# A change to a kernel

A Trainium2 kernel in raw Bass. Each change is traced through the code before it is run; then its result is given, and at the end why.

## The inputs

From the reference program:

~~~python
D_MODEL = 1024
BATCH = 1
SEQ = 512
DEPTH = 1
N_MEM = 256
D_MIX = D_MODEL
D_HYENA = D_MIX // 2
HYENA_GROUPS = 8
HYENA_ORDER = 2
D_MLSTM = D_MIX - D_HYENA
MLSTM_HEADS = 4
MLSTM_HEAD_DIM = D_MLSTM // MLSTM_HEADS
MLSTM_CHUNK = 64
FILTER_BANDS = 16
FILTER_EMB = 1 + 2 * FILTER_BANDS
FILTER_HIDDEN = 64
FILTER_DIRS = 2
FILTER_CH = HYENA_ORDER * FILTER_DIRS * D_HYENA
FILTER_OUT_SCALE = 0.05
DECAY_TARGET = 1e-2
SHORT_DECAY_PCT = 0.3
LONG_DECAY_PCT = 1.5
XATTN_HEADS = 4
XATTN_HEAD_DIM = D_MODEL // XATTN_HEADS
D_FF = 4 * D_MODEL
EPS = 1e-6
HY_COLS = (HYENA_ORDER + 1) * D_HYENA
ML_QK_COLS = 2 * D_MLSTM
ML_GATE_COLS = 4 * MLSTM_HEADS
D_IN_PROJ = HY_COLS + ML_QK_COLS + 2 * D_MLSTM + ML_GATE_COLS
CHUNK = 64
CONV_WIDTH = D_MODEL
CONV_GROUPS = 16
CONV_K = 3
LRU_WIDTH = D_MODEL
LRU_HEADS = 16
LRU_HEAD_DIM = LRU_WIDTH // LRU_HEADS
LRU_CONV_K = 4
LRU_C = 8.0
D_FF_2 = ((-(-8 * D_MODEL // 3)) + 255) // 256 * 256
RMS_EPS = 1e-6
def setup_inputs(seed=0):
    out = dict(first_inputs(seed))
    for name, value in second_inputs(seed + 1).items():
        if name != "x":
            out[name + "_2"] = value
    return out
def setup_inputs(seed=0):
    import zlib
    import numpy as np
    out = dict(_drawn_inputs(seed))
    spreads = {}
    factors = {'hy_filt_freq1': 8.0,
     'hy_filt_freq2': 8.0,
     'hy_norm_g': 4.124,
     'ml_conv_b': 4.245,
     'ml_norm_g': 3.862,
     'norm_x_g': 8.0,
     'norm_mem_g': 8.0,
     'norm_ff_g': 2.793,
     'lru_ba_2': 24.096,
     'lru_bx_2': 8.0,
     'gate_bias_2': 8.0,
     'ln2_g_2': 4.804}
    for name, (base, spread) in spreads.items():
        noise = np.random.default_rng([zlib.crc32(name.encode()), seed]).standard_normal(out[name].shape)
        drawn = base * np.exp(spread * noise) if base else spread * noise
        out[name] = jnp.asarray(drawn.astype(out[name].dtype))
    for name, factor in factors.items():
        out[name] = (out[name] * factor).astype(out[name].dtype)
    return out
~~~

## The kernel

This version passes the check below. Parts that the changes do not touch are left out, as marked.

~~~python
import math
from contextlib import ExitStack
import numpy as np
import concourse.bass as bass
from concourse import mybir
F32 = mybir.dt.float32
F32R = mybir.dt.float32r
ALU = mybir.AluOpType
ACT = mybir.ActivationFunctionType
AX = mybir.AxisListType
P = 128
T = 512
TT = T // P
# ... lines 14 to 16 left out
MEM = 256
EPS = 1e-6
RING = 4
# ... lines 20 to 37 left out
NEAR, FAR, NEAR_KEPT = S_HY + 1, S_HY + 4, S_HY + 5
# ... lines 39 to 54 left out
BLOCKS = N_Z * KT
BLOCKS_FIRST = 2 * KT
FFN_CHUNKS = (8, 8, 6)
COLUMNS = (("mix_g", 8), ("tc0", 12), ("tc1", 12), ("tc2", 12), ("tcb", 12), ("qc0", 8), ("qc1", 8), ("qc2", 8),
# ... lines 59 to 65 stand in the diff
    COL[_name] = _n
    _n += _w
NCOL = 304
assert _n <= NCOL
KB = 1024
SBUF0 = 16512
def blocks_after(step):
    return BLOCKS_FIRST + (BLOCKS - BLOCKS_FIRST) * (step + 1) // STEPS
# ... lines 74 to 77 left out
        self.eng, self.sem, self.n, self.off = eng, sem, 0, 0
    def add(self, ins):
        ins.then_inc(self.sem, 1)
        self.n += 1
    def sync(self):
        self.eng.wait_ge(self.sem, self.off + self.n)
# ... lines 84 to 101 left out
def build(nc, A, out):
    ctx = ExitStack()
    with ctx:
        def at(name, cols, offset, dt=F32):
            return nc.alloc_sbuf_tensor_at("m_" + name, [P, cols], dt, offset=SBUF0 + offset)
        def sem(name):
            return ctx.enter_context(nc.semaphore(name))
# ... lines 109 to 116 left out
        YM = at("YM", 4 * T, 32 * KB, F32R)
        x_in = at("x_in", KT * T, 136 * KB + 128)
        sqx = at("sqx", KT * T, 96 * KB)
# ... lines 120 to 132 stand in the diff
        gate_sum = at("gate_sum", 2 * T, 184 * KB + 128)
        Hc = at("Hc", 2 * TT * T, 152 * KB + 128)
        Hs = at("Hs", 2 * TT * T, 168 * KB + 128)
# ... lines 136 to 159 left out
        skip = at("skip", 2 * T, 120 * KB)
# ... lines 161 to 163 left out
        memf = at("memf", KT * MEM, 56 * KB)
        mem_sq = at("mem_sq", KT * MEM, 48 * KB)
# ... lines 166 to 193 left out
        const = at("const", NCOL + 4 * P, small + 256)
        sums = at("sums", 16, small + 256 + (NCOL + 4 * P) * 4)
        ident = const[:, NCOL:NCOL + P]
        ones = const[:, NCOL + P:NCOL + 2 * P]
        tri = [const[:, NCOL + 2 * P:NCOL + 3 * P], const[:, NCOL + 3 * P:NCOL + 4 * P]]
        rstd = at("rstd", T, small + 7712)
        s0 = at("s0", T, small + 9760)
        s1 = at("s1", T, small + 11808)
        ex = [s0, s1, at("ex2", T, 116 * KB), at("ex3", T, 118 * KB)]
        acc = at("acc", T, small + 13856)
        misc = at("misc", 80, small + 15904)
        def col(name, k=0, rows=P):
            return const[0:rows, COL[name] + k:COL[name] + k + 1]
        def dcol(name, k):
            return const[:, bass.ds(k + COL[name], 1)]
        ps = ctx.enter_context(nc.psum_tensor("ps", [P, 8, T], F32))
# ... lines 210 to 220 left out
        def f(ap):
            return ap.bitcast(F32)
# ... lines 223 to 231 left out
        ld_w3 = sem("ld_w3")
# ... lines 233 to 235 left out
        ld_skip = sem("ld_skip")
        ld_rows = [sem("ld_rows0"), sem("ld_rows1")]
        ld_kept = sem("ld_kept")
        ld_mem = sem("ld_mem")
        dchain = sem("dchain")
        achain = sem("achain")
# ... lines 242 to 248 stand in the diff
        c_inv = sem("c_inv")
        c_root = sem("c_root")
        mem_sum = sem("mem_sum")
# ... lines 252 to 257 left out
        f_sin = sem("f_sin")
        f_tap = sem("f_tap")
        f_sd = sem("f_sd")
# ... lines 261 to 278 left out
        vo_kept = sem("vo_kept")
# ... lines 280 to 321 left out
        mem_sqr = sem("mem_sqr")
# ... lines 323 to 362 left out
        def tokens_of(part):
            return slice(part * HALF, (part + 1) * HALF)
# ... lines 365 to 374 left out
        def causal(n):
            hd, d, j = step_of(n)
            return slice(0, (j + 1) * P) if d else slice(j * P, T)
        def weights(n, tt=None):
            (hd, d, j), r = step_of(n), causal(n)
            at0 = P * (10 + j * (j + 1) // 2) if d else P * (TT * j - j * (j - 1) // 2)
            if tt is None:
                return W[:, at0:at0 + r.stop - r.start]
            return W[:, at0 + tt * P - r.start:at0 + (tt + 1) * P - r.start]
# ... lines 384 to 390 stand in the diff
            return 2 * g + 1 + odd - g // 4
        def in_order(buf, q, half):
            at0 = q * T + half * HALF
# ... lines 394 to 403 left out
        def _(sp):
            def load(n, slot):
                sp.dma_start(raw[:, slot * STRIP:(slot + 1) * STRIP], A["strips"][n]).then_inc(landed[slot], 16)
            def x_pair(i):
                sp.dma_start(x_in[:, 2 * i * T:(2 * i + 2) * T].rearrange("p (k t) -> p k t", k=2),
                             A["x"][2 * i:2 * i + 2].rearrange("k p t -> p k t")).then_inc(ld_x[i], 16)
            sp.dma_start(const[:, 0:NCOL], A["const"][:, 0:NCOL]).then_inc(ld_const, 16)
# ... lines 411 to 418 left out
            sp.dma_start(memf[:], A["mem"]).then_inc(ld_mem, 16)
            full, rest = divmod(N_STRIPS - RING, RING)
            with sp.Fori(0, full) as i:
                for u in range(RING):
                    sp.wait_ge(pe_done, i * RING + u + 1)
                    sp.dma_start(raw[:, u * STRIP:(u + 1) * STRIP],
                                 A["strips"][bass.ds(i * RING + (RING + u), 1)].rearrange("a p c -> (a p) c")
# ... lines 426 to 436 left out
        def _(pool):
            def low(slot):
                for part in range(2):
                    c = slice(slot * STRIP + part * (STRIP // 2), slot * STRIP + (part + 1) * (STRIP // 2))
                    nc.gpsimd.tensor_tensor(w_lo[:, c], raw[:, c], f(w_hi[:, c]), ALU.subtract).then_inc(lo_ready, 1)
# ... lines 442 to 458 left out
            def memory_low(part):
                c = slice(part * 4 * MEM, (part + 1) * 4 * MEM)
                pool.wait_ge(mem_high, 4 * part + 4)
                nc.gpsimd.tensor_tensor(NL[:, c], memf[:, c], f(NH[:, c]), ALU.subtract).then_inc(mem_ready, 1)
            def gate_sums(k):
# ... lines 464 to 467 left out
                nc.gpsimd.tensor_tensor(second, first, second, ALU.subtract).then_inc(gates_two, 1)
            def product_low(o, j):
                pool.wait_ge(q_hi, o * (TT - 1) + j + 1)
                b = (j % 2) * 2
                nc.gpsimd.tensor_tensor(QL[:, 2 * j * T:(2 * j + 2) * T], qs[:, b * T:(b + 2) * T],
                                        f(QH[j // 2][:, b * T:(b + 2) * T]), ALU.subtract).then_inc(p_ready, 1)
            for part in range(2):
                pool.wait_ge(hi_first, part + 1)
                c = slice(part * T, (part + 1) * T)
                nc.gpsimd.tensor_tensor(w_lo[:, c], raw[:, c], f(w_hi[:, c]), ALU.subtract).then_inc(lo_ready, 1)
# ... lines 478 to 499 left out
        def _(pe):
            def three(dst, slot, k, xh, xl, first, last):
                return three_of(dst, w_hi, w_lo, slot * KT + k, xh, xl, first, last)
            def three_of(dst, hi, lo, k, xh, xl, first, last):
                c = slice(k * P, (k + 1) * P)
                pe.matmul(dst, hi[:, c], xh, start=first, stop=False)
                pe.matmul(dst, hi[:, c], xl, start=False, stop=False)
                return pe.matmul(dst, lo[:, c], xh, start=False, stop=last)
# ... lines 508 to 522 left out
                          counts=ready if u == 0 else None)
                    if u == 0 and second is not None:
                        norm(second)
            def norm(n):
# ... lines 527 to 551 stand in the diff
                if n:
                    pe.wait_ge(lo_ready, (n + 1) * 2)
                for step in range(2 * TT):
                    tt, kk = divmod(step, 2) if n else (step % TT, step // TT)
                    k = 2 * i + kk
                    if n == 0 and tt == 0:
# ... lines 558 to 565 stand in the diff
                    pe.matmul(dst, XH[:, a], w_hi[:, c], start=(k == 0), stop=False)
                    pe.matmul(dst, XL[:, a], w_hi[:, c], start=False, stop=False)
                    mm = pe.matmul(dst, XH[:, a], w_lo[:, c], start=False, stop=(k == KT - 1))
                    if step == 2 * TT - 1:
                        mm.then_inc(pe_done, 1)
                    if kk and tt in units:
                        for q in units[tt]:
                            if q == "columns":
                                x_columns()
                            elif q == "memory":
                                pe.wait_ge(f_sd, UNITS - 1)
                                pe.wait_ge(mem_sum, 1)
                                pe.matmul(ps[:, 0, 0:MEM], ones, s0[:, 0:MEM], start=True, stop=True).then_inc(norm_all, 1)
                            else:
                                unit(q)
# ... lines 581 to 586 left out
            pe.wait_ge(ld_feat, 16)
            pe.matmul(ps[0:64, 4, :], feat[0:33, T:T + 64], feat[0:33, 0:T], start=True, stop=True).then_inc(f_hid, 1)
            vo_strip(0, {})
            pe.wait_ge(f_sin, 1)
# ... lines 591 to 608 stand in the diff
                elif g == 3:
                    pe.wait_ge(n_read, 2)
                for odd in range(2):
                    if part == 0 and kt == 0:
                        pe.wait_ge(f_pair, UNITS if o else 2 * odd + 2)
                    for k in range(2):
                        u = 4 * o + 2 * odd + k
                        mm = three(ps[:, spec_bank(g, odd), :], n % RING, kt * 4 + odd * 2 + k, tap(part, 0, u),
                                   tap(part, 1, u), k == 0, k == 1)
                    mm.then_inc(pe_done if odd and g % 4 == 3 else spec_mid, 1)
                if g == 1:
                    pe.wait_ge(vo_kept, N_VO)
# ... lines 621 to 626 left out
            def transposed(bank, b):
                for tt in range(TT):
                    c = slice(b * T + tt // 2 * HALF + tt % 2, b * T + (tt // 2 + 1) * HALF, 2)
                    mm = pe.transpose(ps[:, bank, tt * P:(tt + 1) * P], cbuf[:, c], ident)
                return mm
            def z_turn(m):
# ... lines 633 to 635 left out
                else:
                    pe.wait_ge(vo_kept, N_VO)
# ... lines 638 to 652 left out
            for q, src in enumerate((gA, gE)):
                if q:
                    pe.wait_ge(g_em, 1)
                for d in range(2):
                    for tt in range(TT):
                        c = q * 32 + (d * TT + tt) * 4
                        mm = pe.transpose(ps[:, 7, c:c + 4], src[0:4, d * T + tt * P:d * T + (tt + 1) * P],
                                          ident[0:4, 0:4])
# ... lines 661 to 735 left out
            def forward(o, j):
                if o == 0 and j < 2:
                    pe.wait_ge(lo_ready, (NEAR + 1) * 2)
                    hi, lo, at0 = w_hi, w_lo, NEAR % RING * KT
# ... lines 740 to 753 left out
            def inverse(o, j):
                hi, lo = tables(j)
# ... lines 756 to 1021 left out
        def _(act):
            def high(n, slot, count):
                act.wait_ge(landed[slot], count * 16)
                c = slice(slot * STRIP, (slot + 1) * STRIP)
                if n in kept_hi:
                    act.wait_ge(pe_done, S_HY)
                    act.activation(kept_hi[n][:], raw[:, c], ACT.Copy).then_inc(hi_ready, 1)
                    return
                act.activation(w_hi[:, c], raw[:, c], ACT.Copy).then_inc(hi_ready, 1)
            def ahead(n):
                m = n + 3
                if m < N_STRIPS:
                    high(m, m % RING, m // RING + 1)
# ... lines 1035 to 1037 left out
            def root(n, dst=rstd):
                act.wait_ge(norm_inv, n + 1)
                c = slice(0, MEM if n == 0 else T)
# ... lines 1041 to 1045 left out
            def tiles_out(r, s, e, gain, dh, first=0, second=None):
                for u in range(KT):
# ... lines 1048 to 1050 left out
                    if dh is not None:
                        act.activation(tile(dh, u), tile(h, u), ACT.Copy, scale=gain(u)).then_inc(x_high, 1)
                    if u >= 2:
                        act.wait_ge(summed, 8 * r + u - 1)
                    act.activation((s0, s1)[u % 2][:], tile(h, u), ACT.Square).then_inc(squared, 1)
                    if second is not None:
                        if u:
                            act.wait_ge(summed_two, u)
                        act.activation(e1[:], tile(h, u), ACT.Square, scale=second(u)).then_inc(squared_two, 1)
# ... lines 1060 to 1066 stand in the diff
                    act.activation(tile(XH, k), tile(x_in, k), ACT.Copy, scale=col("mix_g", k)).then_inc(f_xh, 1)
            def x_squares(i):
                c = slice(2 * i * T, (2 * i + 2) * T)
# ... lines 1070 to 1075 stand in the diff
                c = slice(part * T, (part + 1) * T)
                act.activation(w_hi[:, c], raw[:, c], ACT.Copy).then_inc(hi_first, 1)
            act.wait_ge(hi_first, 2)
            act.sem_inc(hi_ready, 1)
            act.wait_ge(ld_const, 16)
# ... lines 1081 to 1087 stand in the diff
            x_highs(3)
            act.wait_ge(f_arg, 1)
            act.activation(hid[0:64, :], red[0:64, :], ACT.Sin).then_inc(f_sin, 1)
            x_squares(0)
            x_squares(1)
            high(2, 2, 1)
            x_squares(2)
# ... lines 1095 to 1114 stand in the diff
                return ps[:, bank, :].rearrange("p (h c) -> p h c", h=4)
            act.wait_ge(pe_done, S_VO + 4)
            act.wait_ge(c_root, 1)
# ... lines 1118 to 1133 stand in the diff
                               scale=misc[:, 76 + tt:77 + tt]).then_inc(vo_kept, 1)
            def spectrum(g):
                part, o, kt = spec_of(g)
# ... lines 1137 to 1139 left out
                act.activation(tile((Hc, Hs)[part], o * TT + kt), ps[:, spec_bank(g, 0), :], ACT.Copy, scale=1.0 / T
                               ).then_inc(spec_in, 1)
            def memory_highs(first, end):
                for k in range(first, end):
                    c = slice(k * MEM, (k + 1) * MEM)
                    act.wait_ge(mem_n, k + 1)
                    act.activation(NH[:, c], memf[:, c], ACT.Copy).then_inc(mem_high, 1)
# ... lines 1147 to 1169 left out
            act.activation(gX[0:4, :], gX[0:4, :], ACT.Exp, scale=-1.0).then_inc(g_exp, 1)
# ... lines 1171 to 1175 left out
            for u in range(1, N_QK):
# ... lines 1177 to 1179 left out
                if u == 3:
                    act.wait_ge(g_rows, 1)
                    act.activation(gE[0:4, :], gE[0:4, :], ACT.Exp, scale=-1.0).then_inc(g_em, 1)
                    act.dma_start(g_kept, gM[0:4, :]).then_inc(ld_kept, 16)
                elif u == 5:
# ... lines 1185 to 1187 left out
            def keep(m):
# ... lines 1189 to 1191 left out
                act.activation(tile(TM, m), ps[:, 4, :], ACT.Copy).then_inc(z_kept, 1)
# ... lines 1193 to 1253 left out
            def values_out(side):
                act.wait_ge(pe_done, V_STRIPS[4 * side + 3] + 1)
# ... lines 1256 to 1262 left out
            def product_high(o, j):
# ... lines 1264 to 1271 left out
                for part in range(2):
                    act.activation(tile(QH[1], 2 + part), ps[:, last_banks[o][part], :], ACT.Copy).then_inc(q_last, 1)
            def evens():
                act.wait_ge(i_done, 2)
                for k in range(2):
                    act.activation(tile(ftmp, k), ps[:, 4 + 2 * k, :], ACT.Copy).then_inc(i_even, 1)
            def squares_out(k):
                for tt in (k, 2 + k):
                    act.wait_ge(sq_in, 2 * k + tt // 2 + 1)
                    act.activation(tile(qs, tt), tview(0, tt), ACT.Square).then_inc(sq_out, 1)
# ... lines 1282 to 1299 left out
            act.activation(misc[:, 0:16], misc[:, 16:32], ACT.Sqrt).then_inc(n_root, 1)
# ... lines 1301 to 1313 left out
                act.activation(tile(XH, 4 + q), ps[:, (0, 1, 4, 5)[q], :], ACT.Copy, scale=col("ml_g", q)
                               ).then_inc(mix_hi, 1)
            def scaled(hd):
                for tt in range(TT):
                    c = slice((12 + hd) * T + tt * P, (12 + hd) * T + (tt + 1) * P)
                    r = misc[:, hd * TT + tt:hd * TT + tt + 1]
                    act.activation(TM[:, c], TM[:, c], ACT.Copy, scale=r).then_inc(y_scaled, 1)
# ... lines 1321 to 1343 left out
            act.activation(misc[:, 0:32], misc[:, 32:64], ACT.Sqrt).then_inc(n_root, 1)
# ... lines 1345 to 1350 left out
            for q in range(4):
                act.wait_ge(y_back, 4 + q + 1)
                b = (6, 7, 4, 5)[q]
                for half in range(2):
                    act.activation(in_order(XH, q, half), dealt(b, half), ACT.Copy, scale=col("hy_g", q)
                                   ).then_inc(mix_hi if half else achain, 1)
            tiles_out(0, S_WOUT, E_WOUT, lambda k: col("x_g", k), YH, first=1)
            root(2)
            def exps(hd):
# ... lines 1360 to 1363 left out
                for tt in range(TT):
                    c = b * TT * MEM + tt * MEM
                    act.activation(PR[:, c:c + MEM], ps[:, 6 + tt // 2, (tt % 2) * MEM:(tt % 2 + 1) * MEM],
                                   ACT.Exp, bias=misc[:, b * 16 + 4 + tt:b * 16 + 5 + tt], scale=1.0 / 16,
                                   accum_out=misc[:, b * 16 + 8 + tt:b * 16 + 9 + tt]).then_inc(s_exp, 1)
            def turned_copy(hd):
# ... lines 1370 to 1373 left out
                act.activation(PT[:, c], ps[:, 2:4, :].rearrange("p a b -> p (a b)"), ACT.Copy).then_inc(s_tcopy, 1)
# ... lines 1375 to 1394 left out
            act.activation(misc[:, 8:16], misc[:, 0:8], ACT.Exp, scale=-1.0).then_inc(sp_exp, 1)
            squares(S_FF + N_FF - 24, 4)
            act.wait_ge(gain_two, 1)
            tiles_out(2, S_FF + 56, E_FF + 56, lambda k: col("gain2", k), XH, second=lambda k: col("fin_g", k))
            def lru_turn(mt):
# ... lines 1400 to 1410 left out
                act.activation(uH[:], t2[1][:], ACT.Copy).then_inc(u_high, 1)
                act.wait_ge(a_in, mt + 1)
                act.activation(atap[:], pA[:, 2:T + 2], ACT.Copy, scale=col("ca2", mt)).then_inc(a_tap, 1)
                ahead(n + 3)
                act.wait_ge(a_full, mt + 1)
                act.activation(tile(AH, mt), yA[:], ACT.Copy).then_inc(a_high, 1)
                ahead(n + 4)
                act.wait_ge(pe_done, n + 6)
                act.activation(t2[6][:], ps[:, 5, :], ACT.Sigmoid, bias=col("ba", mt)).then_inc(achain, 1)
                act.activation(t2[7][:], ps[:, 6, :], ACT.Sigmoid, bias=col("bx", mt)).then_inc(gates_free, 1)
                ahead(n + 5)
                act.wait_ge(gates_free, mt + 1)
                act.activation(t2[8][:], t2[6][:], ACT.Exp, scale=col("rate", mt)).then_inc(lru_a, 1)
                act.activation(t2[10][:], t2[6][:], ACT.Tanh, scale=col("rate", 8 + mt)).then_inc(achain, 1)
                act.wait_ge(lru_a, mt + 1)
                act.activation(a_sq[:], t2[8][:], ACT.Square).then_inc(lru_e, 1)
# ... lines 1427 to 1434 left out
            with act.Fori(0, KT) as m:
                for u in range(4):
                    ahead_in(m, 4, S_MG + u)
                    if u % 2 == 0:
                        act.wait_ge(mg_in, m * 2 + (u // 2 + 1))
                        act.activation((s0, s1)[u // 2][:], (s0, s1)[u // 2][:], ACT.Sigmoid).then_inc(mg_sig, 1)
# ... lines 1441 to 1455 left out
            for u in range(KT - 1):
# ... lines 1457 to 1461 left out
                act.activation((s0, s1)[u % 2][:], tile(h, u), ACT.Square).then_inc(squared, 1)
            act.activation(misc[:, 16:17], ones[:, 0:1], ACT.Sqrt).then_inc(achain, 1)
            act.wait_ge(summed, 32 + KT - 2)
            def half_square(part):
                act.wait_ge(half_sum, part + 1)
                act.activation(s1[:, tokens_of(part)], last_half(part), ACT.Square).then_inc(half_sq, 1)
# ... lines 1468 to 1480 left out
        def _(dve):
            ch = Chain(dve, dchain)
            def split(dh, dl, src, scale, done, n_done=1):
                ch.add(dve.tensor_scalar(dh, src, scale, None, ALU.mult))
                ch.sync()
                dve.scalar_tensor_tensor(dl, src, scale, f(dh), ALU.mult, ALU.subtract).then_inc(done, 1)
            def norm_start(n):
                dve.wait_ge(norm_all, n + 1)
                ch.add(dve.tensor_scalar(s1[:], ps[:, 7, :], 1.0 / D, EPS, ALU.mult, ALU.add))
                ch.sync()
                dve.reciprocal(s0[:], s1[:]).then_inc(norm_inv, 1)
# ... lines 1492 to 1494 left out
            def add_squares(src, to=acc):
                ch.add(dve.tensor_tensor(s1[:], src, src, ALU.mult))
                ch.sync()
                ch.add(dve.tensor_tensor(to[:], to[:], s1[:], ALU.add))
            TWO_PI = 2 * math.pi
            C1 = 6.28125
            C2 = float(np.float32(np.round((TWO_PI - C1) * 2 ** 22) / 2 ** 22))
            C3 = TWO_PI - C1 - C2
            MAGIC = 1.5 * 2 ** 23
            def argument(n):
                dve.wait_ge(f_hid, n + 1)
                rows_ = slice(0, (64, P)[n])
                a, r = s0[rows_, :], s1[rows_, :]
                ch.sync()
                ch.add(dve.tensor_scalar(a, ps[rows_, 4 + n, :], col(("fb1", "fb2")[n], 0, rows_.stop),
                                         col(("fr1", "fr2")[n], 0, rows_.stop), ALU.add, ALU.mult))
# ... lines 1511 to 1513 left out
                ch.add(dve.tensor_scalar(r, r, MAGIC, None, ALU.subtract))
# ... lines 1515 to 1518 left out
                if n:
                    dve.wait_ge(f_sin, 1)
                dve.tensor_scalar(red[rows_, :], a, 3.1415925, -3.1415925, ALU.min, ALU.max).then_inc(f_arg, 1)
            def x_low(k):
                dve.wait_ge(f_xh, k + 1)
                dve.scalar_tensor_tensor(tile(XL, k), tile(x_in, k), col("mix_g", k), f(tile(XH, k)),
                                         ALU.mult, ALU.subtract).then_inc(x_ready, 1)
            def damped(q):
# ... lines 1527 to 1541 stand in the diff
            x_low(1)
            argument(0)
            for k in range(2, KT):
                x_low(k)
            argument(1)
            dve.wait_ge(x_sq, 4)
            ch.add(dve.tensor_tensor(sqx[:, 0:4 * T], sqx[:, 0:4 * T], sqx[:, 4 * T:8 * T], ALU.add))
            ch.sync()
# ... lines 1550 to 1561 stand in the diff
                if q == 4:
                    dve.wait_ge(mem_sqr, 1)
                    dve.tensor_reduce(s0[:, 0:MEM], mem_sq[:].rearrange("p (k m) -> p m k", k=KT), AX.X, ALU.add
                                      ).then_inc(mem_sum, 1)
                damped(q)
            unit_low(UNITS - 2)
            dve.wait_ge(norm_all, 1)
            dve.tensor_scalar(s1[:, 0:MEM], ps[:, 0, 0:MEM], 1.0 / D, EPS, ALU.mult, ALU.add).then_inc(n_read, 1)
            unit_low(UNITS - 1)
            dve.wait_ge(n_read, 1)
            dve.reciprocal(s0[:, MEM:2 * MEM], s1[:, 0:MEM]).then_inc(norm_inv, 1)
            dve.wait_ge(norm_rstd, 1)
            for k in range(KT):
                c = slice(k * MEM, (k + 1) * MEM)
                dve.scalar_tensor_tensor(memf[:, c], memf[:, c], col("mem_g", k), xs[:, 0:MEM], ALU.mult, ALU.mult
                                         ).then_inc(mem_n, 1)
            def combined(g):
                part, o, kt = spec_of(g)
                buf = (Hc, Hs)[part]
                low, high, odd = tile(buf, o * TT + kt), tile(buf, o * TT + 2 + kt), ps[:, spec_bank(g, 1), :]
# ... lines 1582 to 1586 left out
                if part:
                    ch.add(dve.scalar_tensor_tensor(high, odd, 1.0 / T, low, ALU.mult, ALU.subtract))
                else:
                    ch.add(dve.scalar_tensor_tensor(high, odd, -1.0 / T, low, ALU.mult, ALU.add))
                ch.sync()
                dve.scalar_tensor_tensor(low, odd, 1.0 / T, low, ALU.mult, ALU.add).then_inc(spec_out, 1)
            dve.wait_ge(norm_all, 2)
            dve.tensor_scalar(s1[:], ps[:, 5, :], 1.0 / D, EPS, ALU.mult, ALU.add).then_inc(n_read, 1)
# ... lines 1595 to 1597 left out
            dve.reciprocal(xs[:, T:2 * T], s1[:]).then_inc(norm_inv, 1)
# ... lines 1599 to 1607 left out
            def qk_convolved(u):
# ... lines 1609 to 1613 left out
                ch.add(dve.tensor_scalar(s0[:], pbuf[:, 1:T + 1], col("qc1", u), col("qcb", u), ALU.mult, ALU.add))
                ch.sync()
                ch.add(dve.scalar_tensor_tensor(s1[:], pbuf[:, 0:T], col("qc0", u), s0[:], ALU.mult, ALU.add))
# ... lines 1617 to 1682 left out
            dve.tensor_copy(misc[:, 0:64], ps[:, 7, 0:64]).then_inc(g_colsv, 1)
# ... lines 1684 to 1697 left out
            def outputs(unit):
# ... lines 1699 to 1725 left out
                dve.wait_ge(vo_kept, 4 + hd + 1)
# ... lines 1727 to 1757 left out
            def z_lows(k):
                dve.wait_ge(z_high, 4 + k + 1)
                high, low = (buf[:, 2 * k * T:(2 * k + 2) * T].rearrange("p (a c) -> p a c", a=2) for buf in (ZH, ZL))
                dve.tensor_tensor(low, ps[:, 4 + 2 * k:6 + 2 * k, :], f(high), ALU.subtract).then_inc(z_ready, 1)
            z_lows_of(2, 2)
            z_convolved(N_Z - 1)
            def mlstm_sums():
# ... lines 1765 to 1768 left out
                dve.reciprocal(misc[:, 16:32], misc[:, 16:32]).then_inc(n_inv, 1)
            def mlstm_lows(qs_):
                for q in qs_:
                    dve.wait_ge(y_back, q + 1)
                    dve.wait_ge(mix_hi, q + 1)
                    dve.scalar_tensor_tensor(tile(XL, 4 + q), ps[:, (0, 1, 4, 5)[q], :], col("ml_g", q), f(tile(XH, 4 + q)),
                                             ALU.mult, ALU.subtract).then_inc(mixed, 1)
            ta = s0[:]
            for o in range(2):
# ... lines 1778 to 1810 left out
                for part in range(2):
                    dve.wait_ge(q_last, 2 * o + part + 1)
                    dve.tensor_tensor(tile(QL, 6 + part), ps[:, last_banks[o][part], :], f(tile(QH[1], 2 + part)),
                                      ALU.subtract).then_inc(p_last, 1)
# ... lines 1815 to 1821 left out
                for k in range(2):
                    even, odd = ps[:, 4 + 2 * k, :], ps[:, 5 + 2 * k, :]
                    ch.sync()
                    if o == 0:
                        both, diff = v3(tile(gate_sum, k)), tview(4, 2 + k)
# ... lines 1827 to 1834 left out
                        dve.tensor_tensor(odd, odd, s0[:], ALU.add).then_inc(z_sum, 1)
# ... lines 1836 to 1860 left out
            dve.reciprocal(misc[:, 32:64], misc[:, 0:32]).then_inc(n_inv, 1)
# ... lines 1862 to 1874 left out
                    ins = dve.scalar_tensor_tensor(in_order(YM, q, half), dealt(b, half), col("hy_g", q),
                                                   f(in_order(XH, q, half)), ALU.mult, ALU.subtract)
# ... lines 1877 to 1997 left out
            rate = [const[:, COL["rate"] + 8 * i:COL["rate"] + 8 * i + 8] for i in range(2)]
            ch.add(dve.tensor_scalar(rate[0], m[6], -8.0, None, ALU.mult))
            ch.add(dve.tensor_scalar(rate[1], m[6], 8.0, None, ALU.mult))
            ch.add(dve.tensor_tensor(const[:, COL["gain2"]:COL["gain2"] + 8], const[:, COL["fin_g"]:COL["fin_g"] + 8],
                                     const[:, COL["ln1_g"]:COL["ln1_g"] + 8], ALU.mult))
# ... lines 2003 to 2005 left out
            for u in range(KT):
# ... lines 2007 to 2011 left out
                dve.scalar_tensor_tensor(tile(XL, u), tile(h, u), col("gain2", u), f(tile(XH, u)),
                                         ALU.mult, ALU.subtract).then_inc(x_ready, 1)
# ... lines 2014 to 2037 left out
            for mt in range(KT):
# ... lines 2039 to 2053 left out
                dve.tensor_tensor(uL[:], t2[1][:], f(uH[:]), ALU.subtract).then_inc(u_pair, 1)
# ... lines 2055 to 2073 left out
                dve.tensor_tensor(tile(AL, mt), yA[:], f(tile(AH, mt)), ALU.subtract).then_inc(a_ready, 1)
# ... lines 2075 to 2150 left out
            def half_inverse(part):
# ... lines 2152 to 2155 left out
                dve.reciprocal(misc[:, 4 + 2 * part:6 + 2 * part], misc[:, c]).then_inc(half_inv, 1)
# ... lines 2157 to 2203 left out
def kernel(**inputs):
# ... lines 2205 to 2220 left out
    gates = np.zeros((D, P), np.float32)
    for at, g in ((0, 1), (32, 3), (64, 0), (96, 2)):
        gates[:, at:at + 4] = w_in[:, 3584 + 4 * g:3584 + 4 * g + 4]
    keys = strips(x["xa_wk"])
    mixed = np.empty((N_HY + N_KV, P, STRIP), np.float32)
# ... lines 2226 to 2232 left out
    for m in range(KT):
        lru = np.zeros((P, STRIP), np.float32)
        for g, w in enumerate((x["lru_wa_2"], x["lru_wx_2"])):
            for b in range(2):
                lru[b * 64:(b + 1) * 64, g * P + b * 64:g * P + (b + 1) * 64] = w[2 * m + b]
        parts.append(np.stack([x_b[m], c_a[m], x_a[m], b_a[m], g_b[m], lru]))
    woa, wob = strips(x["w_out_a_2"]), strips(x["w_out_b_2"])
    parts.append(np.stack([ga, woa, gb, wob], axis=1).reshape(-1, P, STRIP))
    parts.append(strips(x["w_o_2"]))
    gate, up = strips(x["w_ffn_gate_2"]), strips(x["w_ffn_up_2"])
    both = np.stack([gate, up], axis=1)
    at = 0
    for size in FFN_CHUNKS:
        parts.append(both[at:at + size].reshape(-1, P, STRIP))
        parts.append(strips(x["w_ffn_down_2"][at * P:(at + size) * P]))
        at += size
    all_strips = np.concatenate(parts)
    assert all_strips.shape == (N_STRIPS, P, STRIP), all_strips.shape
    const = np.zeros((P, NCOL + 4 * P), np.float32)
    def put(name, vec, k=0):
        v = np.asarray(vec).reshape(-1, P).T
        const[:, COL[name] + k:COL[name] + k + v.shape[1]] = v
    for name, key in (("mix_g", "norm_mix_g"), ("x_g", "norm_x_g"), ("mem_g", "norm_mem_g"), ("ff_g", "norm_ff_g"),
                      ("fin_g", "final_norm_g"), ("ln1_g", "ln1_g_2"), ("cbb", "conv_b_b_2"), ("ba", "lru_ba_2"),
                      ("bx", "lru_bx_2"), ("lam", "lru_lambda_2"), ("ln2_g", "ln2_g_2"), ("fin2_g", "final_g_2"),
                      ("hy_g", "hy_norm_g"), ("ml_g", "ml_norm_g"), ("tcb", "hy_conv_b"), ("qcb", "ml_conv_b")):
# ... lines 2259 to 2266 left out
    put("gbb", x["gate_bias_2"][1])
    for k, g in enumerate((1, 3, 0, 2)):
        const[0:4, COL["gate_b"] + k] = x["ml_gate_b"][4 * g:4 * g + 4]
# ... lines 2270 to 2277 stand in the diff
    const[:, NCOL + 2 * P:NCOL + 3 * P] = idx[:, None] <= idx[None, :]
    const[:, NCOL + 3 * P:] = idx[:, None] >= idx[None, :]
    features = np.zeros((64, T + 192), np.float32)
    features[0:33, 0:T] = feat.T
# ... lines 2282 to 2288 stand in the diff
        "x": x["x"].T.reshape(KT, P, T),
        "mem": x["mem"].T.reshape(KT, P, MEM).transpose(1, 0, 2).reshape(P, KT * MEM),
        "skip": x["hy_skip"].reshape(1, 2 * T),
    }
    arrays = {k: np.ascontiguousarray(v) for k, v in arrays.items()}
# ... lines 2294 to 2300 left out
    return np.ascontiguousarray(y.reshape(D, T).T).reshape(1, T, D)
~~~

## The check

Each version is built for the chip and then run in the instruction-level simulator with its race detector on. The run must end, and the outputs must be finite and agree with the reference within bounds. A version can fail by a data race, a semaphore race, a deadlock, NaN or inf, wrong values, a read of memory that it has not written, or a refusal by the build. The simulator fills memory that was never written with NaN and refuses most reads of bytes that still belong to an earlier tile.

## Change 1, to the kernel above

~~~diff
--- before.py
+++ after.py
@@ -59,7 +59,7 @@
            ("qcb", 8), ("gate_b", 4), ("x_g", 8), ("mem_g", 8), ("ff_g", 8), ("fin_g", 8), ("ln1_g", 8),
            ("ca0", 8), ("ca1", 8), ("ca2", 8), ("cb0", 8), ("cb1", 8), ("cb2", 8), ("cb3", 8), ("cbb", 8),
            ("ba", 8), ("bx", 8), ("lam", 8), ("gba", 8), ("gbb", 8), ("ln2_g", 8), ("fin2_g", 8),
-           ("hy_g", 4), ("ml_g", 4), ("fb1", 1), ("fr1", 1), ("fb2", 1), ("fr2", 1), ("sgn", 1), ("rate", 16), ("gain2", 8))
+           ("hy_g", 4), ("ml_g", 4), ("fb1", 1), ("fr1", 1), ("fb2", 1), ("fr2", 1), ("rate", 16), ("gain2", 8))
 COL = {}
 _n = 0
 for _name, _w in COLUMNS:
@@ -120,13 +120,18 @@
         taps = [at("taps0", 16 * T // 2, 32 * KB, F32R), at("taps1", 12 * T, 96 * KB, F32R),
                 at("taps2", 8 * T, 136 * KB + 128, F32R), at("taps3", 2 * T, 188 * KB + 128, F32R),
                 at("taps4", 2 * T, 192 * KB + 3584, F32R)]
-        w3 = at("w3", 2 * T, 152 * KB + 128)
+        w3 = [at("w3_0", 2 * T, 152 * KB + 128), at("w3_1", 2 * T, 184 * KB + 128)]
+        w_sum = at("w_sum", 2 * T, 124 * KB)
+        sum_hi = at("sum_hi", 2 * T, 184 * KB + 128, F32R)
+        sum_lo = at("sum_lo", 2 * T, 124 * KB, F32R)
+        diff_hi = [at("diff_hi0", T, 174 * KB + 128, F32R), at("diff_hi1", T, 172 * KB + 128, F32R)]
+        diff_lo = at("diff_lo", 2 * T, 152 * KB + 128, F32R)
+        hid_hl = at("hid_hl", T, 192 * KB + 7712, F32R)
         decay = at("decay", TT * T, 156 * KB + 128)
         sd_a = at("sd_a", 2 * T, 164 * KB + 128)
         damp = [sd_a, at("odd0", 2 * T, 168 * KB + 128), at("odd1", 2 * T, 176 * KB + 128),
                 at("even0", 2 * T, 180 * KB + 128)]
         hid = at("hid", T, 172 * KB + 128)
-        hneg = at("hneg", T, 174 * KB + 128)
         feat = at("feat", T + 192, 176 * KB + 128)
         red = at("red", T, 179 * KB + 128)
         xs = at("xs", 2 * T, 184 * KB + 128)
@@ -242,7 +247,11 @@
         f_hid = sem("f_hid")
         f_arg = sem("f_arg")
         f_zero = sem("f_zero")
-        f_neg = sem("f_neg")
+        f_split = sem("f_split")
+        f_row = sem("f_row")
+        w3_sums = sem("w3_sums")
+        w3_high = sem("w3_high")
+        w3_low = sem("w3_low")
         f_xh = sem("f_xh")
         x_sq = sem("x_sq")
         x_cols = sem("x_cols")
@@ -384,7 +393,7 @@
         def tview(first, tt):
             return TM[:, first * T:(first + 4) * T].rearrange("p (j t c) -> p j t c", j=4, t=TT)[:, :, tt, :]
         def spec_bank(g, odd):
-            return (0, 2, 6, 4)[g % 4] + odd
+            return (2, 0, 6, 4)[g % 4] + odd
         def spec_of(g):
             return g // 4, g // 2 % 2, g % 2
         def spec_count(g, odd):
@@ -527,25 +536,22 @@
                 pe.wait_ge(norm_sum, n)
                 pe.matmul(ps[:, 7, :], ones, acc[:], start=True, stop=True).then_inc(norm_all, 1)
             def unit(q):
-                b = (4, 6, 4, 6, 0, 2, 0, 2)[q]
+                b = q % 2 * 2
                 if q == 0:
-                    pe.wait_ge(f_neg, 1)
-                    pe.wait_ge(f_zero, 2)
-                    pe.wait_ge(ld_w3, 16)
-                elif q == 1:
-                    pe.wait_ge(c_inv, 1)
+                    pe.wait_ge(f_split, 1)
+                    pe.wait_ge(w3_low, 2)
                 elif q == 4:
-                    pe.wait_ge(vo_kept, TT)
+                    pe.wait_ge(w3_low, 4)
+                if q < 2:
+                    pe.wait_ge(vo_kept, 2 * q + 2)
                 if q >= 2:
                     pe.wait_ge(f_sd, q - 1)
                 o, tt = q // TT, q % TT
-                for part, side in enumerate((hid, hneg)):
-                    at_zero = part == 0 and tt == 0
-                    mm = pe.matmul(ps[:, b + part, :], side[:, tt * P:(tt + 1) * P], w3[:, o * T:(o + 1) * T],
-                                   start=True, stop=not at_zero)
-                    if at_zero:
-                        pe.wait_ge(ld_skip, 16)
-                        pe.matmul(ps[:, b, :], ident[0:1, :], skip[0:1, o * T:(o + 1) * T], start=False, stop=True)
+                c = slice(o * T, (o + 1) * T)
+                side = hid_hl[:, tt * P:(tt + 1) * P]
+                for part, (hi, lo) in enumerate(((sum_hi[:, c], sum_lo[:, c]), (diff_hi[o][:], diff_lo[:, c]))):
+                    pe.matmul(ps[:, b + part, :], side, hi, start=True, stop=False)
+                    mm = pe.matmul(ps[:, b + part, :], side, lo, start=False, stop=True)
                 mm.then_inc(f_tap, 1)
             def vo_strip(n, units):
                 i, slot = n % 4, n % RING
@@ -558,8 +564,8 @@
                         pe.wait_ge(lo_ready, kk + 1)
                     if n < 4 and tt == 0:
                         pe.wait_ge(x_ready, k + 1)
-                    if n == 4 and kk == 0 and tt in (0, 2):
-                        pe.wait_ge(f_sd, 3 + tt // 2)
+                    if n == 4 and step == 0:
+                        pe.wait_ge(c_inv, 1)
                     a = slice(k * T + tt * P, k * T + (tt + 1) * P)
                     c = slice(slot * STRIP + kk * T, slot * STRIP + (kk + 1) * T)
                     dst = ps[:, n // 4 * 4 + tt, :]
@@ -591,18 +597,19 @@
             pe.matmul(ps[:, 5, :], feat[0:64, T + 64:T + 192], hid[0:64, :], start=True, stop=True).then_inc(f_hid, 1)
             vo_strip(1, {})
             vo_strip(2, {})
-            vo_strip(3, {0: (0,), 1: ("columns",), 2: (1,), 3: (2, 3)})
-            vo_strip(4, {3: (4,)})
-            vo_strip(5, {1: (5,), 3: (6,)})
-            vo_strip(6, {1: (7,)})
-            vo_strip(7, {0: ("memory",)})
+            vo_strip(3, {2: ("columns",)})
+            vo_strip(4, {2: (0,), 3: (1,)})
+            vo_strip(5, {0: (2,), 1: (3,), 3: (4,)})
+            vo_strip(6, {1: (5,), 3: (6,)})
+            vo_strip(7, {1: (7,), 3: ("memory",)})
             for g in range(8):
                 part, o, kt = spec_of(g)
                 n = S_SPEC + part
                 if g % 4 == 0:
                     pe.wait_ge(lo_ready, (n + 1) * 2)
-                if g < 2:
+                if g == 0:
                     pe.wait_ge(f_sd, UNITS)
+                elif g == 1:
                     pe.wait_ge(n_read, 1)
                 elif g >= 4:
                     pe.wait_ge(spec_out, g - 3)
@@ -1060,7 +1067,7 @@
             act.dma_start(feat[0:64, :], A["feat"]).then_inc(ld_feat, 16)
             act.dma_start(const[:, NCOL:], A["const"][:, NCOL:]).then_inc(ld_blocks, 16)
             act.wait_ge(f_zero, 1)
-            act.activation(misc[64:P, 72:73], hid[64:P, 0:1], ACT.Copy).then_inc(achain, 1)
+            act.activation(misc[64:P, 72:73], misc[64:P, 73:74], ACT.Copy).then_inc(achain, 1)
             def x_highs(i):
                 act.wait_ge(ld_x[i], 16)
                 for k in (2 * i, 2 * i + 1):
@@ -1070,6 +1077,8 @@
                 act.activation(sqx[:, c], x_in[:, c], ACT.Square).then_inc(x_sq, 1)
             def unit_high(q):
                 act.wait_ge(f_sd, q + 1)
+                if q % TT == 0:
+                    act.wait_ge(f_row, q // TT + 1)
                 act.activation(tap_pair(0, q), damp[q % 4][:], ACT.Copy).then_inc(f_hi, 1)
             act.wait_ge(landed[0], 16)
             for part in range(2):
@@ -1081,7 +1090,8 @@
             x_highs(0)
             high(1, 1, 1)
             x_highs(1)
-            act.dma_start(w3[:], A["w3"]).then_inc(ld_w3, 16)
+            for side in range(2):
+                act.dma_start(w3[side][:], A["w3"][side]).then_inc(ld_w3, 16)
             act.dma_start(skip[0:1, :], A["skip"]).then_inc(ld_skip, 16)
             act.dma_start(decay[:], A["decay"]).then_inc(ld_decay, 16)
             x_highs(2)
@@ -1095,20 +1105,17 @@
             x_squares(3)
             ahead(0)
             act.wait_ge(f_arg, 2)
-            act.activation(hid[0:64, :], red[0:64, :], ACT.Sin).then_inc(f_sin, 1)
-            act.activation(hid[64:P, 1:T], red[64:P, 1:T], ACT.Sin).then_inc(f_sin, 1)
-            act.wait_ge(f_zero, 1)
-            act.wait_ge(f_sin, 3)
-            act.activation(hneg[:, 1:T], hid[:, 1:T], ACT.Copy, scale=col("sgn")).then_inc(f_neg, 1)
+            act.activation(hid[:], red[:], ACT.Sin).then_inc(f_sin, 1)
+            act.wait_ge(f_sin, 2)
+            act.activation(hid_hl[:], hid[:], ACT.Copy).then_inc(f_sin, 1)
             ahead(1)
+            act.wait_ge(w3_sums, 1)
+            act.activation(sum_hi[:], w_sum[:], ACT.Copy).then_inc(w3_high, 1)
             act.wait_ge(c_inv, 1)
             act.activation(misc[:, 76:80], misc[:, 72:76], ACT.Sqrt).then_inc(c_root, 1)
-            act.wait_ge(ld_mem, 16)
-            act.activation(mem_sq[:], memf[:], ACT.Square).then_inc(mem_sqr, 1)
+            act.wait_ge(w3_sums, 2)
+            act.activation(diff_hi[0][:], w3[0][:, 0:T], ACT.Copy).then_inc(w3_high, 1)
             ahead(2)
-            unit_high(0)
-            ahead(3)
-            unit_high(1)
             def tokens(dst, at0):
                 return dst[:, at0:].rearrange("p (h t c) -> p h t c", h=4, t=TT)
             def heads(bank):
@@ -1118,16 +1125,23 @@
             for tt in range(TT):
                 act.activation(tokens(VX, 0)[:, :, tt, 0:P], heads(tt), ACT.Copy, scale=misc[:, 76 + tt:77 + tt]
                                ).then_inc(vo_kept, 1)
+            act.wait_ge(f_split, 1)
+            act.activation(diff_hi[1][:], w3[0][:, T:2 * T], ACT.Copy).then_inc(w3_high, 1)
+            ahead(3)
+            act.wait_ge(ld_mem, 16)
+            act.activation(mem_sq[:], memf[:], ACT.Square).then_inc(mem_sqr, 1)
+            unit_high(0)
             ahead(4)
+            unit_high(1)
             unit_high(2)
+            ahead(5)
             unit_high(3)
-            ahead(5)
             unit_high(4)
+            ahead(6)
             unit_high(5)
-            ahead(6)
             unit_high(6)
+            ahead(7)
             unit_high(7)
-            ahead(7)
             act.wait_ge(pe_done, S_VO + 8)
             for tt in range(TT):
                 act.activation(tokens(TM, 12 * T)[:, :, tt, :], heads(4 + tt), ACT.Sigmoid,
@@ -1527,15 +1541,23 @@
                 dve.wait_ge(f_tap, q + 1)
                 if q >= 4:
                     dve.wait_ge(f_pair, q - 3)
-                b = (4, 6, 4, 6, 0, 2, 0, 2)[q]
+                b = q % 2 * 2
                 dec = tile(decay, q % TT).rearrange("p (a c) -> p a c", a=1).to_broadcast([P, 2, T])
                 dve.tensor_tensor(damp[q % 4][:].rearrange("p (a c) -> p a c", a=2), ps[:, b:b + 2, :], dec, ALU.mult
                                   ).then_inc(f_sd, 1)
+                if q % TT == 0:
+                    both, other = damp[q % 4][0:1, 0:T], damp[q % 4][0:1, T:2 * T]
+                    if q == 0:
+                        dve.wait_ge(ld_skip, 16)
+                    dve.wait_ge(f_sd, q + 1)
+                    ch.add(dve.scalar_tensor_tensor(s1[0:1, :], other, 0.5, skip[0:1, q // TT * T:(q // TT + 1) * T],
+                                                    ALU.mult, ALU.add))
+                    ch.sync()
+                    dve.scalar_tensor_tensor(both, both, 0.5, s1[0:1, :], ALU.mult, ALU.add).then_inc(f_row, 1)
             def unit_low(q):
                 dve.wait_ge(f_hi, q + 1)
                 dve.tensor_tensor(tap_pair(1, q), damp[q % 4][:], f(tap_pair(0, q)), ALU.subtract).then_inc(f_pair, 1)
-            dve.memset(hid[64:P, 0:1], 0.0).then_inc(f_zero, 1)
-            dve.memset(hneg[:, 0:1], 0.0).then_inc(f_zero, 1)
+            dve.memset(misc[64:P, 73:74], 0.0).then_inc(f_zero, 1)
             ch.add(dve.memset(VX[:].rearrange("p (a c) -> p a c", c=P + 1)[:, :, P:P + 1], 1.0))
             dve.wait_ge(ld_const, 16)
             x_low(0)
@@ -1550,12 +1572,25 @@
             ch.add(dve.tensor_tensor(sqx[:, 0:2 * T], sqx[:, 0:2 * T], sqx[:, 2 * T:4 * T], ALU.add))
             ch.sync()
             dve.tensor_tensor(acc[:], sqx[:, 0:T], sqx[:, T:2 * T], ALU.add).then_inc(norm_sum, 1)
+            dve.wait_ge(f_sin, 3)
+            dve.tensor_tensor(hid_hl[64:P, :], hid[64:P, :], f(hid_hl[64:P, :]), ALU.subtract).then_inc(f_split, 1)
+            dve.wait_ge(ld_w3, 32)
+            dve.tensor_tensor(w_sum[:], w3[0][:], w3[1][:], ALU.add).then_inc(w3_sums, 1)
             dve.wait_ge(x_cols, 1)
             ch.add(dve.tensor_scalar(misc[:, 68:72], ps[:, 6, 0:TT], 1.0 / D, EPS, ALU.mult, ALU.add))
             ch.sync()
             dve.reciprocal(misc[:, 72:76], misc[:, 68:72]).then_inc(c_inv, 1)
+            dve.wait_ge(w3_sums, 1)
+            dve.tensor_tensor(w3[0][:], w3[0][:], w3[1][:], ALU.subtract).then_inc(w3_sums, 1)
+            def side_lows(o):
+                c = slice(o * T, (o + 1) * T)
+                dve.wait_ge(w3_high, o + 2)
+                dve.tensor_tensor(sum_lo[:, c], w_sum[:, c], f(sum_hi[:, c]), ALU.subtract).then_inc(w3_low, 1)
+                dve.tensor_tensor(diff_lo[:, c], w3[0][:, c], f(diff_hi[o][:]), ALU.subtract).then_inc(w3_low, 1)
+            side_lows(0)
             dve.wait_ge(ld_decay, 16)
             damped(0)
+            side_lows(1)
             damped(1)
             for q in range(2, UNITS):
                 unit_low(q - 2)
@@ -2270,8 +2305,6 @@
     for name, key in (("fb1", "hy_filt_b1"), ("fr1", "hy_filt_freq1"), ("fb2", "hy_filt_b2"), ("fr2", "hy_filt_freq2")):
         const[0:64, COL[name]] = x[key]
         const[64:P, COL[name]] = x[key]
-    const[0:64, COL["sgn"]] = 1.0
-    const[64:P, COL["sgn"]] = -1.0
     idx = np.arange(P)
     const[:, NCOL:NCOL + P] = np.eye(P)
     const[:, NCOL + P:NCOL + 2 * P] = 1.0
@@ -2282,7 +2315,8 @@
     features[0:33, T:T + 64] = x["hy_filt_w1"]
     features[:, T + 64:T + 128] = x["hy_filt_w2"]
     features[:, T + 128:] = x["hy_filt_w2"]
-    w3 = x["hy_filt_w3"].reshape(64, 2, 2, T).transpose(2, 0, 1, 3).reshape(P, 2 * T)
+    w3 = x["hy_filt_w3"].reshape(64, 2, 2, T).transpose(2, 0, 1, 3).reshape(2, 64, 2 * T)
+    w3 = np.concatenate([w3, w3], axis=1)
     arrays = {
         "strips": all_strips, "const": const, "feat": features, "w3": w3,
         "decay": decay.reshape(TT, P, T).transpose(1, 0, 2).reshape(P, TT * T),
~~~

### Trace

1. The hunks in diff order.
- `COLUMNS`: `sgn` goes, so later columns move down by one.
- Buffers: `w3` becomes two 2T buffers (152 KB+128 and 184 KB+128). New are `w_sum`, `sum_hi`, `sum_lo`, `diff_hi`, `diff_lo` and `hid_hl`; `hneg` goes.
- Semaphores: `f_neg` goes; `f_split`, `f_row`, `w3_sums`, `w3_high`, `w3_low` come.
- `spec_bank`: groups 0 and 1 swap banks (2 then 0).
- `unit`: banks become `q % 2 * 2`, waits change, and there are four matmuls in F32R pairs.
- `vo_strip`: for n == 4 a `c_inv` wait replaces the `f_sd` waits. The schedule of units moves later, and the `n_read` wait falls to g == 1 only.
- ACT: the warm-up reads `misc[64:P, 73:74]`; there are two `w3` loads, one full Sin, the high copies, and a new order of `ahead` and `unit_high`.
- DVE: `damped` gains a row-0 fix through `s1`; the zero memset moves to `misc`; the split, the sum, the difference and `side_lows` are added.
- Host: `sgn` goes, and `w3` is shaped [2, 128, 2T].

2. Byte ranges of the new buffers. 2T fp32 is 4 KB and T is 2 KB.
- `w3_0` is 152 to 156 KB (+128), the same bytes as `diff_lo`.
- `w3_1` is 184 to 188 KB (+128), the same bytes as `sum_hi` and `xs`.
- `w_sum` and `sum_lo` share 124 to 128 KB; `skip` ends at 124 KB.
- `diff_hi0` is 174 to 176 KB (+128), the old `hneg`. `diff_hi1` is 172 to 174 KB (+128), the bytes of `hid`.
- `hid_hl` lies at 192 KB+7712, just after `taps4`, which ends at 192 KB+7680.
So four pairs share bytes, and each needs an order between the last use of the old name and the first write of the new.

3. The pair `hid` and `diff_hi1`. `hid` is last read by the copy to `hid_hl` on ACT and by the DVE subtract that increments `f_split`. ACT runs `act.wait_ge(f_split, 1)` before writing `diff_hi[1]`, and `f_split` follows `f_sin` 3, which the copy itself raised. The PE's read of `hid[0:64]` came before `f_hid` 2, hence before `f_arg` 2 and the second Sin. This pair is closed.

4. The pairs `w_sum`/`sum_lo` and `w3_0`/`diff_lo`. `side_lows(o)` writes each range in place from itself, element for element. Before that, ACT's reads must be over: `w3_high` counts sum_hi = 1, diff_hi0 = 2, diff_hi1 = 3. `side_lows(0)` waits for 2, so `sum_hi` has read all of `w_sum` and `diff_hi[0]` its half of `w3[0]`. `side_lows(1)` waits for 3. The DVE's own in-place difference raised `w3_sums` to 2, which ACT awaited before raising `w3_high` to 2. Both pairs are closed.

5. The pair `w3_1` and `sum_hi`. The DVE issues, in order:
`dve.tensor_tensor(w_sum[:], w3[0][:], w3[1][:], ALU.add).then_inc(w3_sums, 1)`, then the wait for `x_cols`, three operations on `misc` ending in `c_inv`, `dve.wait_ge(w3_sums, 1)`, and
`dve.tensor_tensor(w3[0][:], w3[0][:], w3[1][:], ALU.subtract).then_inc(w3_sums, 1)`.
The second reads all of `w3_1`.
ACT issues `act.wait_ge(w3_sums, 1)` and then `act.activation(sum_hi[:], w_sum[:], ACT.Copy).then_inc(w3_high, 1)`, which writes those same 4 KB.
Does anything put the subtract before that write? The subtract is what takes `w3_sums` to 2, and ACT waits only for 1. ACT's wait for 2 stands after the write, ahead of `diff_hi[0]`.

6. Does anything put the write after the subtract indirectly? ACT's instructions before the write are the `hid_hl` copy and `ahead(1)`, which is `high(4, 0, 2)`: it waits for `landed[0]` at 32. That load follows `pe_done` 1, strip 0 of the PE, and carries nothing from the subtract. The reverse order, write before subtract, would need the DVE to wait on `w3_high` or on another signal that proves the write complete; its first wait on `w3_high` is in `side_lows(0)`, after the subtract, and none of its waits ahead of the subtract proves the write. The Trainium skill's architecture page says that engines run in parallel and synchronize only through semaphores, so the two accesses are unordered.

7. Which comes first in time? The DVE must first wait for `x_cols`, raised in `vo_strip(3)` on the PE, while ACT can start the copy once the add is done and strip 4 has landed. Were the copy first, `w3[1]` would hold the rounded sum w3_0 + w3_1, and the difference would become about -w3_1: finite and wrong. Either way the read and the write have no edge, which a race detector needs no particular timing to report.

8. The remaining waits, for deadlock. `ld_w3` reaches 32 from two DMAs of 16. `f_sin` reaches 3 from two Sins and the copy. Unit 0 stands in `vo_strip(4)` and waits for `f_split` 1, `w3_low` 2 and `vo_kept` 2; `vo_kept` needs `pe_done` at `S_VO + 4` and `c_root`, both from before strip 4 ends. `unit(4)` needs `w3_low` 4: `side_lows(1)` follows `damped(0)`, which of the units needs only unit 0, and `diff_hi[1]` comes after the four `vo_kept` copies. `ahead(5)` loads strip 8, needing strip 4 finished; strip 4's units 0 and 1 wait on nothing later than `vo_kept` 4. No cycle appears.

9. PSUM and taps. Units use banks 0 to 3 once `vo_kept` is 2 (banks 0 and 1) or 4 (banks 2 and 3); strips 4 to 7 use banks 4 to 7, with bank 6's column sums read before `c_inv`. Unit q ≥ 2 waits for `f_sd` q-1, the read of the same banks two units before. For g == 0 banks 2 and 3 wait for `f_sd` 8. For g == 1 bank 0 waits for `n_read` 1, the read of the memory sums. These close.

10. The row-0 fix and operand rules. For q = 0 the DVE waits for its own `f_sd` 1, uses `s1[0:1]`, syncs, and raises `f_row`; `unit_high(0)` waits for `f_row` 1 and `unit_high(4)` for 2. Half of (sum + difference) restores the forward tap, plus skip. All operands start at partition 0, except the `[64:P]` split, whose two inputs share a start quadrant. The new matmuls have F32R on both sides. `misc[64:P, 73:74]` is memset before `f_zero`, which ACT awaits; the later reciprocal's write of `misc[:, 72:76]` comes long after, behind `c_inv`'s chain through ACT's own `f_arg` work.

11. Weighing. Step 5 is certain on every schedule, as the printed lines hold no edge between the DVE read of `w3_1` and the ACT write of `sum_hi`. Wrong values in step 7 depend on timing and come after it. The forecast is a data race on the 4 KB at 184 KB+128.

Verdict before the run: it fails with a data race (chance of passing: 3 in 100).

### Result

The version failed with a data race.

~~~text
RaceCondition: Single-core race (core 0)
READ(m_w3_1_66) without proper synchronization with prior op WRITE(m_sum_hi_68) which is Activation instruction #29, but this READ is only synchronized with Activation instructions through #27.
Prior Instruction I-5655 : ACT Activation wait:S[w3_sums]>=1 out=[dt.float32r@m_sum_hi_68_set:[[1024, 128], [1, 1024]]] in=[dt.float32@m_w_sum_67_set:[[1024, 128], [1, 1024]], 0, 1, 0] func=ActivationFunctionType.Copy  update:S[w3_high]++1
Current Instruction I-6975 : DVE TensorTensor wait:S[w3_sums]>=1 out=[dt.float32@m_w3_0_65_set:[[1024, 128], [1, 1024]]] in=[dt.float32@m_w3_0_65_set:[[1024, 128], [1, 1024]], dt.float32@m_w3_1_66_set:[[1024, 128], [1, 1024]]] op=AluOpType.subtract  update:S[w3_sums]++1
~~~

## Trying a fix

Step 5 found this fault. The message's READ of `m_w3_1_66` is the DVE subtract and its WRITE of `m_sum_hi_68` is Activation #29, released by `w3_sums` 1. A repair can hold that write until the subtract's increment, count 2; raising ACT's wait supplies it.

~~~diff
--- before.py
+++ after.py
@@ -1110,5 +1110,5 @@
             act.activation(hid_hl[:], hid[:], ACT.Copy).then_inc(f_sin, 1)
             ahead(1)
-            act.wait_ge(w3_sums, 1)
+            act.wait_ge(w3_sums, 2)
             act.activation(sum_hi[:], w_sum[:], ACT.Copy).then_inc(w3_high, 1)
             act.wait_ge(c_inv, 1)
~~~

With the wait at 2, the write of `sum_hi` follows the subtract's read of `w3_1`. The new risk is a deadlock: the subtract needs `x_cols` from `vo_strip(3)`, but strip 3's high copy is `ahead(0)`, before the wait, so no cycle appears. The counts of `w3_high` stay as they were. A second fault could still be hidden, above all at 124 KB, where left-out buffers may share bytes with `w_sum`. Chance of passing: 80 in 100.

The patched version passed the check.

The pass confirms the cause and clears the forecast's worry about 124 KB for this check; the patched version was not run on a chip. The patch cures the fault. The `sum_hi` copy can no longer overlap the subtract, and `c_root`'s Sqrt, which needs only `c_inv`, now waits for the subtract too. Dropping the patched wait and moving the copy below the later `act.wait_ge(w3_sums, 2)`, still ahead of the `diff_hi[0]` copy, would spare the Sqrt that. The try's reasoning on deadlock rests partly on left-out lines, among them the body of `x_columns` and most of the Pool's instructions; the run ended, so no deadlock arose in this check.

## Why change 1 failed

The deciding rule is the Trainium skill's architecture page: engines run in parallel and synchronize only through semaphores. Before the change, `w3` was one buffer at 152 KB+128, and no high copy was laid over it, so no such order was needed. A chip would be harmed too: when the write wins, the subtract reads the rounded sum and yields about -`w3[1]` as the difference (not run).

The trace in hindsight. Step 5 decided it, and step 6 ruled out an indirect edge. Step 7's write-first case is the order the run took.

False steps:
- Step 2, "four pairs share bytes": there are more. `sum_hi` also shares bytes with `gate_sum` and with `xs`, which the step lists but does not count, `diff_lo` with `Hc`, and both `diff_hi` buffers with `Hs`. If `small`, whose definition is left out, is 192 KB, `hid_hl` also has the bytes of `rstd`.
- Step 5, "three operations on `misc`": there are two instructions, `tensor_scalar` and `reciprocal`, with a wait between.
- Step 8, "`ahead(5)` loads strip 8": the SP queue loads it; `ahead(5)` waits for `landed` and copies its high part.
- Step 10, "except the `[64:P]` split": the memset and the ACT warm-up on `misc[64:P]` also start at 64.
- Step 10, "ACT's own `f_arg` work": the DVE raises `f_arg`; the order comes from the DVE's waits on `f_xh` and `f_sin`, which ACT raises after the warm-up.

To carry over. When a new buffer is laid over bytes that another engine still reads, check that its writer is ordered after every one of those reads, by a wait for the last read's count or for any signal that is sent only after that read has completed. The signal that makes the writer's own source ready may cover only an earlier read.
